# Threshold search of the top-k selection stage split into a bf16 pass over the upper bits and an fp32 pass over the lower bits

A Trainium2 kernel in raw Bass, reviewed for correctness before it was run.

## The reference

~~~python
import jax, jax.numpy as jnp
from jax import lax
import numpy as np
D_MODEL = 1024
BATCH = 1
SEQ = 1024
DEPTH = 2
HEAD_DIM = 64
N_HEADS = D_MODEL // HEAD_DIM
N_HEADS_A = N_HEADS // 2
N_HEADS_B = N_HEADS - N_HEADS_A
N_HEADS_C = N_HEADS
IDX_HEADS = 16
IDX_DIM = 64
TOPK_MAX = 256
DIL_PATTERNS = ((128, 1), (512, 4), (2048, 16))
Q_BLOCK = 128
D_FF = 2816
CONV_WIDTH = 3
P_DIM = 256
ROPE_THETA = 10000.0
EPS = 1e-6
N_EVEN = (DEPTH + 1) // 2
N_ODD = DEPTH // 2
EVEN_SPLITS = (N_HEADS_A * HEAD_DIM,) * 3 + (N_HEADS_A,) + (N_HEADS_B * HEAD_DIM,) * 3 + (IDX_HEADS * IDX_DIM, IDX_DIM, IDX_HEADS)
WIN_EVEN = int(sum(EVEN_SPLITS))
WIN_ODD = 3 * N_HEADS_C * HEAD_DIM
kernel_name = "fox_dsa_dilated_hybrid_trunk"
def rmsnorm(x, g):
    xf = x.astype(jnp.float32)
    y = xf * lax.rsqrt(jnp.mean(xf * xf, axis=-1, keepdims=True) + EPS)
    return (y * g.astype(jnp.float32)).astype(x.dtype)
def rope(x, pos):
    half = x.shape[-1] // 2
    inv_freq = ROPE_THETA ** (-jnp.arange(half, dtype=jnp.float32) / half)
    ang = pos.astype(jnp.float32)[:, None] * inv_freq[None, :]
    cos = jnp.cos(ang)[None, :, None, :]
    sin = jnp.sin(ang)[None, :, None, :]
    xf = x.astype(jnp.float32)
    x1, x2 = xf[..., :half], xf[..., half:]
    return jnp.concatenate([x1 * cos - x2 * sin, x2 * cos + x1 * sin], axis=-1).astype(x.dtype)
def fox_attention(q, k, v, log_f):
    B, S, H, D = q.shape
    scale = D ** -0.5
    c = jnp.cumsum(log_f, axis=1).transpose(0, 2, 1)
    kpos = jnp.arange(S)
    def block(i):
        t0 = i * Q_BLOCK
        qb = lax.dynamic_slice_in_dim(q, t0, Q_BLOCK, axis=1)
        cb = lax.dynamic_slice_in_dim(c, t0, Q_BLOCK, axis=2)
        s = jnp.einsum('bqhd,bkhd->bhqk', qb, k, preferred_element_type=jnp.float32) * scale
        s = s + cb[..., :, None] - c[..., None, :]
        qpos = t0 + jnp.arange(Q_BLOCK)
        causal = kpos[None, :] <= qpos[:, None]
        prob = jax.nn.softmax(jnp.where(causal[None, None], s, -jnp.inf), axis=-1)
        return jnp.einsum('bhqk,bkhd->bqhd', prob.astype(v.dtype), v)
    out = lax.map(block, jnp.arange(S // Q_BLOCK))
    return out.transpose(1, 0, 2, 3, 4).reshape(B, S, H, D)
def dsa_attention(q, k, v, q_idx, k_idx, w_idx, topk):
    B, S, H, D = q.shape
    scale = D ** -0.5
    kpos = jnp.arange(S)
    gather = jax.vmap(lambda arr, idx: arr[idx])
    def block(i):
        t0 = i * Q_BLOCK
        qpos = t0 + jnp.arange(Q_BLOCK)
        qi = lax.dynamic_slice_in_dim(q_idx, t0, Q_BLOCK, axis=1)
        wi = lax.dynamic_slice_in_dim(w_idx, t0, Q_BLOCK, axis=1).astype(jnp.float32)
        qb = lax.dynamic_slice_in_dim(q, t0, Q_BLOCK, axis=1)
        logits = jnp.einsum('bqhd,bkd->bqhk', qi, k_idx, preferred_element_type=jnp.float32)
        score = jnp.einsum('bqh,bqhk->bqk', wi, jax.nn.relu(logits))
        visible = kpos[None, :] <= qpos[:, None]
        score = jnp.where(visible[None], score, -jnp.inf)
        _, sel = lax.top_k(score, topk)
        valid = sel <= qpos[None, :, None]
        ks = gather(k, sel)
        vs = gather(v, sel)
        s = jnp.einsum('bqhd,bqkhd->bhqk', qb, ks, preferred_element_type=jnp.float32) * scale
        s = jnp.where(valid[:, None], s, -jnp.inf)
        prob = jax.nn.softmax(s, axis=-1)
        return jnp.einsum('bhqk,bqkhd->bqhd', prob.astype(v.dtype), vs)
    out = lax.map(block, jnp.arange(S // Q_BLOCK))
    return out.transpose(1, 0, 2, 3, 4).reshape(B, S, H, D)
def dilated_window(q, k, v, window, dil):
    B, S, H, D = q.shape
    span = window // dil
    unit = dil * Q_BLOCK
    s_pad = -(-S // unit) * unit
    n_chunk = s_pad // unit
    scale = D ** -0.5
    def to_sub(x):
        x = jnp.pad(x, ((0, 0), (0, s_pad - S), (0, 0), (0, 0)))
        x = x.reshape(B, s_pad // dil, dil, H, D).transpose(0, 2, 1, 3, 4)
        return x.reshape(B, dil, n_chunk, Q_BLOCK, H, D)
    def with_prev(x):
        prev = jnp.pad(x, ((0, 0), (0, 0), (1, 0), (0, 0), (0, 0), (0, 0)))[:, :, :-1]
        return jnp.concatenate([prev, x], axis=3)
    qs = to_sub(q)
    kk = with_prev(to_sub(k))
    vv = with_prev(to_sub(v))
    s = jnp.einsum('brcqhd,brckhd->brchqk', qs, kk, preferred_element_type=jnp.float32) * scale
    qi = jnp.arange(Q_BLOCK)[:, None]
    kj = jnp.arange(2 * Q_BLOCK)[None, :]
    dist = qi + Q_BLOCK - kj
    band = (dist >= 0) & (dist <= span)
    before_start = (jnp.arange(n_chunk) == 0)[:, None, None] & (kj < Q_BLOCK)[None]
    mask = band[None] & ~before_start
    s = jnp.where(mask[None, None, :, None], s, -jnp.inf)
    m = jnp.max(s, axis=-1, keepdims=True)
    e = jnp.exp(s - m)
    den = jnp.sum(e, axis=-1)
    o = jnp.einsum('brchqk,brckhd->brcqhd', e, vv.astype(jnp.float32)) / den.transpose(0, 1, 2, 4, 3)[..., None]
    lse = (m[..., 0] + jnp.log(den)).transpose(0, 1, 2, 4, 3)
    o = o.reshape(B, dil, s_pad // dil, H, D).transpose(0, 2, 1, 3, 4).reshape(B, s_pad, H, D)[:, :S]
    lse = lse.reshape(B, dil, s_pad // dil, H).transpose(0, 2, 1, 3).reshape(B, s_pad, H)[:, :S]
    return o, lse
def dilated_attention(q, k, v):
    outs, lses = [], []
    for window, dil in DIL_PATTERNS:
        o, lse = dilated_window(q, k, v, window, dil)
        outs.append(o)
        lses.append(lse)
    alpha = jax.nn.softmax(jnp.stack(lses, axis=0), axis=0)
    return jnp.einsum('pbsh,pbshd->bshd', alpha, jnp.stack(outs, axis=0)).astype(q.dtype)
def even_mixer(h, w_in, b_f, qn_a, kn_a, qn_b, kn_b, w_out):
    B, S, _ = h.shape
    pos = jnp.arange(S)
    topk = min(TOPK_MAX, S // 4)
    proj = h @ w_in
    cuts = [int(c) for c in np.cumsum(EVEN_SPLITS)[:-1]]
    qa, ka, va, fa, qb, kb, vb, qi, ki, wi = jnp.split(proj, cuts, axis=-1)
    heads = lambda t, n: t.reshape(B, S, n, HEAD_DIM)
    qa = rmsnorm(heads(qa, N_HEADS_A), qn_a)
    ka = rmsnorm(heads(ka, N_HEADS_A), kn_a)
    log_f = jax.nn.log_sigmoid(fa.astype(jnp.float32) + b_f.astype(jnp.float32))
    out_a = fox_attention(qa, ka, heads(va, N_HEADS_A), log_f)
    qb = rope(rmsnorm(heads(qb, N_HEADS_B), qn_b), pos)
    kb = rope(rmsnorm(heads(kb, N_HEADS_B), kn_b), pos)
    qi = rope(qi.reshape(B, S, IDX_HEADS, IDX_DIM), pos) * (IDX_DIM ** -0.5)
    ki = rope(ki[:, :, None, :], pos)[:, :, 0, :]
    wi = wi * (IDX_HEADS ** -0.5)
    out_b = dsa_attention(qb, kb, heads(vb, N_HEADS_B), qi, ki, wi, topk)
    merged = jnp.concatenate([out_a.reshape(B, S, -1), out_b.reshape(B, S, -1)], axis=-1)
    return merged @ w_out
def odd_mixer(h, w_in, qn_c, kn_c, w_out):
    B, S, _ = h.shape
    pos = jnp.arange(S)
    q, k, v = jnp.split(h @ w_in, 3, axis=-1)
    q = rope(rmsnorm(q.reshape(B, S, N_HEADS_C, HEAD_DIM), qn_c), pos)
    k = rope(rmsnorm(k.reshape(B, S, N_HEADS_C, HEAD_DIM), kn_c), pos)
    v = v.reshape(B, S, N_HEADS_C, HEAD_DIM)
    return dilated_attention(q, k, v).reshape(B, S, -1) @ w_out
def causal_dwconv(x, w, b):
    c = x.shape[-1]
    y = lax.conv_general_dilated(x, w[:, None, :].astype(x.dtype), window_strides=(1,),
                                 padding=[(CONV_WIDTH - 1, 0)],
                                 dimension_numbers=('NWC', 'WIO', 'NWC'),
                                 feature_group_count=c)
    return y + b
def conv_ffn(h, w_gate, w_up, conv_w, conv_b, w_down):
    g = causal_dwconv(h @ w_gate, conv_w, conv_b)
    return (jax.nn.gelu(g) * (h @ w_up)) @ w_down
def setup_inputs(seed: int = 0) -> dict:
    key = jax.random.key(seed)
    ks = jax.random.split(key, 24)
    f32 = jnp.float32
    nrm = lambda k, shape, sc: jax.random.normal(k, shape, f32) * sc
    gain = lambda k, shape: 1.0 + 0.05 * jax.random.normal(k, shape, f32)
    return {
        "x": nrm(ks[0], (BATCH, SEQ, D_MODEL), 1.0),
        "p": nrm(ks[1], (DEPTH, BATCH, SEQ, P_DIM), 1.0),
        "norm_mix": gain(ks[2], (DEPTH, D_MODEL)),
        "w_in_even": nrm(ks[3], (N_EVEN, D_MODEL, WIN_EVEN), D_MODEL ** -0.5),
        "b_forget": 3.0 + 0.5 * jax.random.normal(ks[4], (N_EVEN, N_HEADS_A), f32),
        "q_norm_a": gain(ks[5], (N_EVEN, HEAD_DIM)),
        "k_norm_a": gain(ks[6], (N_EVEN, HEAD_DIM)),
        "q_norm_b": gain(ks[7], (N_EVEN, HEAD_DIM)),
        "k_norm_b": gain(ks[8], (N_EVEN, HEAD_DIM)),
        "w_in_odd": nrm(ks[9], (N_ODD, D_MODEL, WIN_ODD), D_MODEL ** -0.5),
        "q_norm_c": gain(ks[10], (N_ODD, HEAD_DIM)),
        "k_norm_c": gain(ks[11], (N_ODD, HEAD_DIM)),
        "w_out": nrm(ks[12], (DEPTH, D_MODEL, D_MODEL), 0.5 * D_MODEL ** -0.5),
        "norm_ffn": gain(ks[13], (DEPTH, D_MODEL)),
        "w_gate": nrm(ks[14], (DEPTH, D_MODEL, D_FF), D_MODEL ** -0.5),
        "w_up": nrm(ks[15], (DEPTH, D_MODEL, D_FF), D_MODEL ** -0.5),
        "conv_w": nrm(ks[16], (DEPTH, CONV_WIDTH, D_FF), CONV_WIDTH ** -0.5),
        "conv_b": nrm(ks[17], (DEPTH, D_FF), 0.02),
        "w_down": nrm(ks[18], (DEPTH, D_FF, D_MODEL), 0.5 * D_FF ** -0.5),
        "norm_ple": gain(ks[19], (DEPTH, D_MODEL)),
        "w_ple_gate": nrm(ks[20], (DEPTH, D_MODEL, D_MODEL), D_MODEL ** -0.5),
        "w_ple_proj": nrm(ks[21], (DEPTH, P_DIM, D_MODEL), 0.5 * P_DIM ** -0.5),
    }
def reference(x, p, norm_mix, w_in_even, b_forget, q_norm_a, k_norm_a, q_norm_b, k_norm_b,
              w_in_odd, q_norm_c, k_norm_c, w_out, norm_ffn, w_gate, w_up, conv_w, conv_b,
              w_down, norm_ple, w_ple_gate, w_ple_proj):
    for i in range(DEPTH):
        h = rmsnorm(x, norm_mix[i])
        j = i // 2
        if i % 2 == 0:
            x = x + even_mixer(h, w_in_even[j], b_forget[j], q_norm_a[j], k_norm_a[j],
                               q_norm_b[j], k_norm_b[j], w_out[i])
        else:
            x = x + odd_mixer(h, w_in_odd[j], q_norm_c[j], k_norm_c[j], w_out[i])
        h = rmsnorm(x, norm_ffn[i])
        x = x + conv_ffn(h, w_gate[i], w_up[i], conv_w[i], conv_b[i], w_down[i])
        gate = jax.nn.sigmoid(rmsnorm(x, norm_ple[i]) @ w_ple_gate[i])
        x = x + gate * (p[i] @ w_ple_proj[i])
    return x
_drawn_inputs = setup_inputs
def setup_inputs(seed=0):
    import zlib
    import numpy as np
    out = dict(_drawn_inputs(seed))
    spreads = {}
    factors = {'norm_mix': 4.154,
     'q_norm_a': 8.0,
     'k_norm_a': 8.0,
     'q_norm_b': 8.0,
     'k_norm_b': 8.0,
     'q_norm_c': 8.0,
     'k_norm_c': 8.0,
     'conv_b': 6.852,
     'norm_ple': 8.0}
    for name, (base, spread) in spreads.items():
        noise = np.random.default_rng([zlib.crc32(name.encode()), seed]).standard_normal(out[name].shape)
        drawn = base * np.exp(spread * noise) if base else spread * noise
        out[name] = __import__('jax').numpy.asarray(drawn.astype(out[name].dtype))
    for name, factor in factors.items():
        out[name] = (out[name] * factor).astype(out[name].dtype)
    return out
~~~

## The kernel before

This version passed the check below.

Parts that the change does not touch are left out, as marked.

~~~python
from contextlib import ExitStack
import numpy as np
import concourse.bass as bass
from concourse import mybir
ALU = mybir.AluOpType
ACT = mybir.ActivationFunctionType
AX_X = mybir.AxisListType.X
F32 = mybir.dt.float32
F32R = mybir.dt.float32r
I32 = mybir.dt.int32
P = 128
D = 1024
SEQ = 1024
NT = SEQ // P
KD = D // P
HD = 64
FF = 2816
NFB = FF // P
PD = 256
IDXH = 16
TOPK = 256
TSEL = TOPK // P
EPS = 1e-6
NEG = -1e30
DIL = ((128, 1), (512, 4), (2048, 16))
SCALE = HD ** -0.5
QA, KA, VA, QB, KB_, VB, QI = (512 * n for n in range(7))
TAIL = 4096
F_AT, KI_AT, WI_AT = TAIL, TAIL + 8, TAIL + 72
TAILW = 88
EVEN_SRC = [0, 512, 1024, 1544, 2056, 2568, 3080, 3592]
def host_tables():
    half = HD // 2
    inv = (np.float32(10000.0) ** (-np.arange(half, dtype=np.float32) / np.float32(half))).astype(np.float32)
    ang = (np.arange(SEQ, dtype=np.float32)[:, None] * inv[None, :]).astype(np.float32)
    cos, sin = np.cos(ang), np.sin(ang)
    rope = np.stack([np.concatenate([cos, cos], 1), np.concatenate([-sin, sin], 1)]).astype(np.float32)
    dist = np.arange(P)[:, None] + (SEQ - P) - np.arange(SEQ)[None, :]
    causal = np.where(dist >= 0, 0.0, NEG).astype(np.float32)
    mult = np.zeros(dist.shape)
    for window, step in DIL:
        mult += (dist >= 0) & (dist <= window) & (dist % step == 0)
    dil = np.where(mult > 0, np.log(np.maximum(mult, 1)) / SCALE, NEG).astype(np.float32)
    square = np.stack([np.eye(P), np.triu(np.ones((P, P))), np.ones((P, P))]).astype(np.float32)
    bits = np.broadcast_to((1 << np.arange(30, -1, -1)).astype(np.int32), (P, 31))
    seen = (np.arange(P)[:, None] + P * np.arange(TSEL, NT)[None, :] + 1).astype(np.float32)
    return {"c_rope": rope, "c_mask": np.stack([causal, dil]), "c_square": square,
            "c_bits": np.ascontiguousarray(bits), "c_seen": seen}
def mm3(pe, out, a_hi, a_lo, b_hi, b_lo, start, stop):
    pe.matmul(out, a_hi, b_lo, start=start, stop=False)
    pe.matmul(out, a_lo, b_hi, start=False, stop=False)
    return pe.matmul(out, a_hi, b_hi, start=False, stop=stop)
class Stage:
    used = []
    def __init__(self, nc, name):
# ... lines 56 to 61 left out
    def sb(self, name, shape, dt=F32):
        return self.ctx.enter_context(self.nc.sbuf_tensor(f"{self.name}_{name}", shape, dt))
    def ps(self, name, shape, dt=F32):
        return self.ctx.enter_context(self.nc.psum_tensor(f"{self.name}_{name}", shape, dt))
    def sem(self, name):
        self.used.append(self.nc.alloc_semaphore(f"{self.name}_{name}"))
# ... lines 68 to 74 left out
def transpose_stage(nc, name, src, hi, lo, ident, kb, gain=None):
# ... lines 76 to 79 left out
    with Stage(nc, name) as st:
# ... lines 81 to 104 left out
        def _(act):
            if gain is not None:
                for t in range(NT):
                    if t:
                        act.wait_ge(squares, t)
                    act.activation(sq[:], src[:, t, :], ACT.Square, accum_out=ss[:, t:t + 1]).then_inc(squares, 1)
            for t in range(NT):
                for h in range(nbank):
# ... lines 113 to 116 left out
        def _(dve):
# ... lines 118 to 125 left out
            if gain is not None:
                dve.wait_ge(squares, NT)
                dve.tensor_scalar(ss[:], ss[:], 1.0 / width, EPS, ALU.mult, ALU.add).then_inc(mean, 1)
                dve.wait_ge(rstd_ready, 1)
                dve.wait_ge(gain_in, 16)
# ... lines 131 to 150 left out
def dense_stage(nc, name, hi, lo, pieces, strip_w, chunks=2, store=None, resid=None, stats=None,
                loop=0, tails=0, rstd_strips=()):
    S = len(pieces)
    kc = KD // chunks
    widths = [strip_w] * (S - 1) + [tails or strip_w]
    NB = 4
    stat_strips = stats.shape[2] * HD // strip_w if stats is not None else 0
    with Stage(nc, name) as st:
# ... lines 159 to 171 left out
        def strips(engine, body):
            if loop:
                with engine.Fori(0, loop) as i:
                    for b in range(2):
                        body(2 * i + b, b, strip_w, strip_w)
# ... lines 177 to 239 left out
        def _(dve):
# ... lines 241 to 245 left out
            def body(s, b, w, w_next):
                if w_next:
                    split(s + 1, 1 - b, w_next)
                for t in range(NT):
                    if resid is not None:
                        dve.wait_ge(filled, NT * s + t + 1)
                        cols = resid[:, t, bass.ds(s * strip_w, w)]
                        dve.tensor_tensor(cols, acc[:, t % NB, 0:w], cols, ALU.add).then_inc(bank_free, 1)
                    if stats is not None and (not isinstance(s, int) or s < stat_strips):
                        u = NT * s + t
# ... lines 256 to 259 left out
                        g = w // HD
                        dve.tensor_reduce(stats[:, t, bass.ds(s * (strip_w // HD), g)],
                                          sq[:, 0:g * HD].rearrange("p (g d) -> p g d", d=HD), AX_X, ALU.add).then_inc(summed, 1)
            if stats is not None:
                dve.sem_inc(squared, 2)
# ... lines 265 to 267 left out
        if stats is not None:
            @block.gpsimd
            def _(pool):
                g = strip_w // HD
                pool.memset(half[:], -0.5).then_inc(rstd_step, 1)
                for n, s in enumerate(rstd_strips):
                    part = stats[:, :, s * g:(s + 1) * g]
                    pool.wait_ge(summed, NT * (s + 1) + 1)
                    pool.tensor_scalar(part, part, 1.0 / HD, EPS, ALU.mult, ALU.add).then_inc(rstd_step, 1)
                    pool.wait_ge(rstd_step, 2 * n + 2)
                    pool.tensor_tensor(part, part, half[:], ALU.pow).then_inc(rstd_step, 1)
# ... lines 279 to 295 left out
def attention_stage(nc, name, proj, q_at, k_at, v_at, nh, rope, q_gain, k_gain, rstd, q_grp, k_grp,
                    masks, decay, merged, m_at, ident):
    AUG = 4 if decay is not None else 0
    with Stage(nc, name) as st:
# ... lines 300 to 335 left out
        LOOP = nh // 2 - 1
        ORDER = [3, 2, 1, 0, 4, 5, 6, 7]
        LONG = [sum(t >= 4 for t in ORDER[:i + 1]) for i in range(NT)]
        def heads(engine, body):
            with engine.Fori(0, LOOP) as j:
                for b in range(2):
                    body(2 * j + b, b, True)
# ... lines 343 to 345 left out
        def _(sp):
# ... lines 347 to 351 left out
            def load(h, b):
                for i, at in enumerate((q_at, k_at)):
                    sp.dma_start(raw[:, b, i, :, :],
                                 proj[:, bass.ds(h * HD + at, HD)].rearrange("(t p) c -> p t c", p=P)).then_inc(raw_in[b], 16)
            def dup(h, b):
                sp.wait_ge(lo_done, 4 * h + 4)
                for part in (kh, kl):
                    sp.dma_start(part[HD:P, b, :].bitcast(F32), part[0:HD, b, :].bitcast(F32)).then_inc(dup_in[b], 16)
            def load_v(h, b):
                sp.dma_start(v[:, b, :, :], proj[:, bass.ds(h * HD + v_at, HD)].rearrange("(t p) c -> p t c", p=P)).then_inc(v_in[b], 16)
            for b in range(2):
                load(b, b)
            load_v(0, 0)
            with sp.Fori(0, LOOP) as j:
                for b in range(2):
                    dup(2 * j + b, b)
# ... lines 368 to 378 left out
        def _(pool):
# ... lines 380 to 385 left out
            if rope is not None:
                half = HD // 2
                for i in range(2):
                    bc = lambda a, b: gains[:, i:i + 1, a:b].to_broadcast([P, NT, b - a])
                    link(pool.tensor_tensor(cos_g[:, i, :, :], cs[:, 0, :, :], bc(0, HD), ALU.mult))
                    link(pool.tensor_tensor(sin_g[:, i, :, 0:half], cs[:, 1, :, 0:half], bc(half, HD), ALU.mult))
# ... lines 392 to 395 left out
            def body(h, b, more):
# ... lines 397 to 403 left out
                for i, grp in enumerate((q_grp, k_grp)):
                    go(pool.tensor_tensor(xn[:, i, :, :], raw[:, b, i, :, :],
                                          rstd[:, :, bass.ds(h + grp, 1)].to_broadcast([P, NT, HD]), ALU.mult))
                settle()
                pool.sem_inc(raw_free, 1)
                pool.wait_ge(stage_free, 4 * h + 4)
                if rope is None:
                    for i in range(2):
                        go(pool.tensor_tensor(stage[:, b, i, :, 0:HD], xn[:, i, :, :],
                                              gains[:, i:i + 1, :].to_broadcast([P, NT, HD]), ALU.mult))
                        rows = decay[:, :, bass.ds(h * 2 + i, 1), :].rearrange("p t o c -> p t (o c)")
                        go(pool.tensor_copy(stage[:, b, i, :, HD:HD + AUG], rows))
                else:
# ... lines 417 to 421 left out
                    settle()
                    go(pool.tensor_tensor(stage[:, b, :, :, :].rearrange("p i t d -> p (i t) d"), flat(ra), flat(rb), ALU.add))
                settle()
                pool.sem_inc(stage_ready, 1)
            with pool.Fori(0, nh // 2) as j:
                for b in range(2):
                    body(2 * j + b, b, True)
# ... lines 429 to 431 left out
        def _(act):
            def hi_part(h, b, n):
                i, half = n // 2, n % 2
                act.wait_ge(turned, 4 * h + n + 1)
                cols = slice(half * 512, half * 512 + 512)
                if AUG:
                    act.activation((qaug, kaug)[i][HD:HD + AUG, b, cols], ps_t[HD:HD + AUG, :], ACT.Copy)
                act.activation((q2, kh)[i][0:HD, b, cols], ps_t[0:HD, :], ACT.Copy).then_inc(hi_done, 1)
            def exps(u, i):
                keys = (ORDER[i] + 1) * P
                act.wait_ge(max_done, u + 1)
                act.activation(p[:, i % 2, 0:keys], ps_s[:, i % 2, 0:keys], ACT.Exp, bias=nmax[:, i % 2:i % 2 + 1], scale=-1.0,
                               accum_out=den[:, i % 4:i % 4 + 1]).then_inc(exp_done, 1)
            def body(h, b, more):
                for i, t in enumerate(ORDER):
# ... lines 447 to 465 left out
        def _(dve):
            def lo_part(h, b, n):
                i, half = n // 2, n % 2
                cols = slice(half * 512, half * 512 + 512)
                dve.wait_ge(hi_done, 4 * h + n + 1)
                if i == 0:
                    dve.tensor_tensor(q2[HD:P, b, cols], ps_t[0:HD, :], q2[0:HD, b, cols].bitcast(F32), ALU.subtract).then_inc(lo_done, 1)
                else:
                    dve.tensor_tensor(kl[0:HD, b, cols], ps_t[0:HD, :], kh[0:HD, b, cols].bitcast(F32), ALU.subtract).then_inc(lo_done, 1)
            def row_max(u, i):
                t = ORDER[i]
                dve.wait_ge(s_done, u + 1)
                dve.sem_inc(seen, 1)
                s = ps_s[:, i % 2, 0:(t + 1) * P]
                dve.tensor_tensor_reduce(s, s, masks[t], -SCALE, 1e38, ALU.add, ALU.min,
                                         nmax[:, i % 2:i % 2 + 1]).then_inc(max_done, 1)
            def normalise(h, i):
# ... lines 483 to 485 left out
                dve.wait_ge(rden_ready, u + 1)
                dve.tensor_scalar(merged[:, ORDER[i], bass.ds(h * HD + m_at, HD)], ps_o[:, 0:HD], rden[:, i % 2:i % 2 + 1],
                                  None, ALU.mult).then_inc(norm_done, 1)
            def body(h, b, more):
# ... lines 490 to 507 left out
        def _(pe):
# ... lines 509 to 531 left out
            def head_ready(h, b):
                pe.wait_ge(dup_in[b], (h - b) * 16 + 32)
            def values(h, b, i):
                t = ORDER[i]
                pe.wait_ge(ea_done, h * NT + (i + 2))
# ... lines 537 to 542 left out
            def body(h, b, more):
                pe.wait_ge(v_in[b], (h - b) * 8 + 16)
                for i, t in enumerate(ORDER):
# ... lines 546 to 558 left out
                    elif more:
                        if i + 2 == NT:
                            head_ready(h + 1, 1 - b)
                        logits(i + 2 - NT, 1 - b)
                    values(h, b, i)
                    if i < 4 and more:
                        turn(h + 1, 1 - b, i)
# ... lines 566 to 575 left out
def decay_stage(nc, name, proj, b_forget, square, decay, nh):
    with Stage(nc, name) as st:
# ... lines 578 to 593 left out
        def _(dve):
# ... lines 595 to 599 left out
            dve.wait_ge(loaded, 32)
            link(dve.tensor_tensor(f[:], f[:], bias[:].to_broadcast([P, NT, nh]), ALU.add))
            dve.wait_ge(astep, 3)
            link(dve.scalar_tensor_tensor(lf[:], f[:], 0.0, a[:], ALU.min, ALU.subtract))
# ... lines 604 to 630 left out
SELW = sel_at(NT)
NSEL = NT - TSEL
def indexer_stage(nc, name, proj, rope, score, ident):
    T0 = TSEL
    QW = NSEL * P
    with Stage(nc, name) as st:
        cs = st.sb("cs", [P, 2, NT, HD])
        ki = st.sb("ki", [P, NT, HD])
        wi = st.sb("wi", [P, NT, IDXH])
        raw = st.sb("raw", [P, 2, NSEL, HD])
        ra = st.sb("ra", [P, NT, HD])
        rb = st.sb("rb", [P, NT, HD])
# ... lines 643 to 656 left out
        LOOP = IDXH // 2 - 1
        SC = HD ** -0.5 * IDXH ** -0.5
        def heads(engine, body):
            with engine.Fori(0, LOOP) as j:
                for b in range(2):
                    body(2 * j + b, b, True)
# ... lines 663 to 665 left out
        def _(sp):
# ... lines 667 to 671 left out
            def load(h, b):
                sp.dma_start(raw[:, b, :, :], proj[T0 * P:SEQ, bass.ds(h * HD + QI, HD)].rearrange("(t p) c -> p t c", p=P)).then_inc(raw_in[b], 16)
            load(0, 0)
            load(1, 1)
            sp.wait_ge(lo_done, 2)
            for part in (kh, kl):
                sp.dma_start(part[HD:P, :].bitcast(F32), part[0:HD, :].bitcast(F32)).then_inc(dup_in, 16)
            with sp.Fori(0, LOOP) as j:
                for b in range(2):
                    sp.wait_ge(raw_free, 2 * j + b + 1)
# ... lines 682 to 684 left out
        def _(pool):
            half = HD // 2
            def rotate(dst, x, t0, n, before):
                pool.tensor_tensor(ra[:, 0:n, :], x, cs[:, 0, t0:t0 + n, :], ALU.mult).then_inc(pool_step, 1)
                pool.tensor_tensor(rb[:, 0:n, 0:half], x[:, :, half:HD], cs[:, 1, t0:t0 + n, 0:half], ALU.mult).then_inc(pool_step, 1)
                pool.tensor_tensor(rb[:, 0:n, half:HD], x[:, :, 0:half], cs[:, 1, t0:t0 + n, half:HD], ALU.mult).then_inc(pool_step, 1)
                before(3)
                pool.tensor_tensor(dst, ra[:, 0:n, :], rb[:, 0:n, :], ALU.add).then_inc(pool_step, 1)
                before(4)
            pool.memset(score[:], 0.0).then_inc(zeroed, 1)
            pool.wait_ge(tab_in, 64)
            rotate(stage[:, 1, :, :], ki[:], 0, NT, lambda k: pool.wait_ge(pool_step, k))
            pool.sem_inc(stage_ready, 1)
            with pool.Fori(0, IDXH // 2) as j:
                for b in range(2):
                    h = 2 * j + b
                    pool.wait_ge(raw_in[b], (h - b) * 8 + 16)
                    pool.wait_ge(stage_free, h + 1)
                    rotate(stage[:, b, 0:NSEL, :], raw[:, b, :, :], T0, NSEL,
                           lambda k: pool.wait_ge(pool_step, h * 4 + (4 + k)))
                    pool.sem_inc(raw_free, 1)
                    pool.sem_inc(stage_ready, 1)
        halves = [(0, 4), (4, NSEL)]
        @block.scalar
        def _(act):
            def hi_part(h, b, n):
                lo_t, hi_t = halves[n]
                act.wait_ge(turned, h * 2 + (3 + n))
                act.activation(q2[0:HD, b, lo_t * P:hi_t * P], ps_t[0:HD, n, 0:(hi_t - lo_t) * P], ACT.Copy).then_inc(hi_done, 1)
            def body(h, b, more):
                for t in range(T0, NT):
                    u = h * NSEL + (t - T0)
                    act.wait_ge(s_done, u + 1)
                    act.wait_ge(acc_done, u + 1)
# ... lines 719 to 728 left out
        def _(dve):
            def lo_part(h, b, n):
                lo_t, hi_t = halves[n]
                dve.wait_ge(hi_done, h * 2 + (3 + n))
                dve.tensor_tensor(q2[HD:P, b, lo_t * P:hi_t * P], ps_t[0:HD, n, 0:(hi_t - lo_t) * P],
                                  q2[0:HD, b, lo_t * P:hi_t * P].bitcast(F32), ALU.subtract).then_inc(lo_done, 1)
            def body(h, b, more):
                for t in range(T0, NT):
                    u = h * NSEL + (t - T0)
                    cols = score[:, sel_at(t):sel_at(t + 1)]
                    dve.wait_ge(relu_done, u + 1)
                    dve.sem_inc(s_free, 1)
                    dve.scalar_tensor_tensor(cols, r[:, t % 2, 0:(t + 1) * P], wi[:, t, bass.ds(h, 1)], cols,
                                             ALU.mult, ALU.add).then_inc(acc_done, 1)
                    if t - T0 < 2 and more:
                        lo_part(h + 1, 1 - b, t - T0)
# ... lines 745 to 756 left out
        def _(pe):
            def turn(h, b, n):
                lo_t, hi_t = halves[n]
                if n == 0:
                    pe.wait_ge(stage_ready, h + 2)
                pe.wait_ge(lo_done, h * 2 + (1 + n))
                pe.sem_inc(seen, 1)
                for k in range(lo_t, hi_t):
                    mm = pe.transpose(ps_t[0:HD, n, (k - lo_t) * P:(k - lo_t + 1) * P], stage[:, b, k, :], ident)
                mm.then_inc(turned, 1)
                if n == 1:
                    pe.wait_ge(turned, h * 2 + 4)
                    pe.sem_inc(stage_free, 1)
            def body(h, b, more):
                pe.wait_ge(lo_done, h * 2 + 4)
                for t in range(T0, NT):
                    u = h * NSEL + (t - T0)
                    pe.wait_ge(s_free, u + 1)
                    for at in range(0, (t + 1) * P, 512):
                        end = min(at + 512, (t + 1) * P)
                        q = q2[:, b, (t - T0) * P:(t - T0 + 1) * P]
                        pe.matmul(ps_s[:, t % 2, at:end], q, kl[:, at:end], start=True, stop=False)
                        mm = pe.matmul(ps_s[:, t % 2, at:end], q, kh[:, at:end], start=False, stop=True)
                    mm.then_inc(s_done, 1)
                    if t - T0 < 2 and more:
                        turn(h + 1, 1 - b, t - T0)
            pe.sem_inc(s_free, 2)
            pe.wait_ge(stage_ready, 1)
            for n in range(2):
                for k in range(4):
                    mm = pe.transpose(ps_t[0:HD, n, k * P:(k + 1) * P], stage[:, 1, n * 4 + k, :], ident)
                mm.then_inc(turned, 1)
            pe.wait_ge(turned, 2)
            pe.sem_inc(stage_free, 2)
            for n in range(2):
                turn(0, 0, n)
            pe.wait_ge(dup_in, 32)
            heads(pe, body)
def select_stage(nc, name, score, bits, seen, causal, y):
    with Stage(nc, name) as st:
        thr = st.sb("thr", [P, NSEL], I32)
        cand = st.sb("cand", [P, NSEL], I32)
        cnt = st.sb("cnt", [P, NSEL])
        ok = st.sb("ok", [P, NSEL], I32)
        sign = st.sb("sign", [P, NSEL])
        want = st.sb("want", [P, NSEL])
        tmp = st.sb("tmp", [P, NSEL])
        junk = st.sb("junk", [P, SELW])
        eq = st.sb("eq", [P, SEQ])
        zeros = st.sb("zeros", [P, SEQ])
        step = st.sem("step")
        block = st.block()
        tiles = [(t, slice(sel_at(t), sel_at(t + 1)), t - TSEL) for t in range(TSEL, NT)]
        @block.vector
        def _(dve):
            n = [0]
            def link(ins):
                ins.then_inc(step, 1)
                n[0] += 1
                dve.wait_ge(step, n[0])
            def tick(ins):
                ins.then_inc(step, 1)
                n[0] += 1
            link(dve.memset(zeros[:], 0.0))
            link(dve.memset(thr[:], 0))
            for t, cols, i in tiles:
                diag = slice(cols.stop - P, cols.stop)
                link(dve.tensor_tensor(score[:, diag], score[:, diag], causal[:, SEQ - P:SEQ], ALU.add))
                tick(dve.tensor_scalar(junk[:, cols], score[:, cols], 0.0, 0.0, ALU.is_ge, ALU.add, accum_out=cnt[:, i:i + 1]))
            dve.wait_ge(step, n[0])
            link(dve.tensor_scalar(tmp[:], cnt[:], float(TOPK), None, ALU.is_ge))
            link(dve.tensor_scalar(sign[:], tmp[:], 2.0, -1.0, ALU.mult, ALU.add))
            link(dve.tensor_scalar(want[:], seen, -1.0, float(2 * TOPK - 1), ALU.mult, ALU.add))
            link(dve.tensor_tensor(want[:], want[:], tmp[:], ALU.mult))
            link(dve.scalar_tensor_tensor(want[:], seen, float(TOPK - 1), want[:], ALU.subtract, ALU.add))
            for t, cols, i in tiles:
                diag = slice(cols.stop - P, cols.stop)
                link(dve.tensor_scalar(y[:, cols], score[:, cols], sign[:, i:i + 1], None, ALU.mult))
                link(dve.scalar_tensor_tensor(y[:, diag], causal[:, SEQ - P:SEQ], 4.0, y[:, diag], ALU.mult, ALU.add))
            before = n[0]
            per_bit = 4 + NSEL
            with dve.Fori(0, 31) as bit:
                dve.tensor_tensor(cand[:], thr[:], bits[:, bass.ds(bit, 1)].to_broadcast([P, NSEL]), ALU.bitwise_or).then_inc(step, 1)
                dve.wait_ge(step, bit * per_bit + (before + 1))
                for t, cols, i in tiles:
                    dve.tensor_scalar(junk[:, cols], y[:, cols], cand[:, i:i + 1].bitcast(F32), 0.0, ALU.is_ge, ALU.add,
                                      accum_out=cnt[:, i:i + 1]).then_inc(step, 1)
                dve.wait_ge(step, bit * per_bit + (before + 1 + NSEL))
                dve.tensor_tensor(ok[:], cnt[:], want[:], ALU.is_ge).then_inc(step, 1)
                dve.wait_ge(step, bit * per_bit + (before + 2 + NSEL))
                dve.tensor_tensor(ok[:], ok[:], bits[:, bass.ds(bit, 1)].to_broadcast([P, NSEL]), ALU.mult).then_inc(step, 1)
                dve.wait_ge(step, bit * per_bit + (before + 3 + NSEL))
                dve.tensor_tensor(thr[:], thr[:], ok[:], ALU.bitwise_or).then_inc(step, 1)
                dve.wait_ge(step, bit * per_bit + (before + 4 + NSEL))
            n[0] = before + 31 * per_bit
            link(dve.tensor_tensor(sign[:], sign[:], thr[:].bitcast(F32), ALU.mult))
            for t, cols, i in tiles:
                w = (t + 1) * P
                g, s, level = y[:, cols], score[:, cols], sign[:, i:i + 1]
                tick(dve.tensor_scalar(g, s, level, 0.0, ALU.is_gt, ALU.add, accum_out=cnt[:, i:i + 1]))
                link(dve.tensor_scalar(eq[:, 0:w], s, level, None, ALU.is_equal))
                link(dve.tensor_scalar(tmp[:, i:i + 1], cnt[:, i:i + 1], -1.0, float(TOPK), ALU.mult, ALU.add))
                link(dve.tensor_tensor_scan(junk[:, 0:w], eq[:, 0:w], zeros[:, 0:w], 0.0, ALU.add, ALU.add))
                link(dve.scalar_tensor_tensor(junk[:, 0:w], junk[:, 0:w], tmp[:, i:i + 1], eq[:, 0:w], ALU.is_le, ALU.mult))
                link(dve.tensor_tensor(g, g, junk[:, 0:w], ALU.add))
                link(dve.tensor_scalar(s, g, 1.0, -NEG, ALU.subtract, ALU.mult))
def ffn_stage(nc, name, hi, lo, w_gate, w_up, w_down, conv_w, conv_b, x, ident):
    NG = NFB // 2
    with Stage(nc, name) as st:
        cw4 = st.sb("cw4", [4 * NFB, P])
        cw = st.sb("cw", [P, 4, NFB])
        raw = [st.sb(f"raw_{n}", [P, 2, 1024]) for n in "gud"]
        w_hi = [st.sb(f"w_hi_{n}", [P, 2, 1024], F32R) for n in "gud"]
        w_lo = [st.sb(f"w_lo_{n}", [P, 2, 1024], F32R) for n in "gud"]
        g = st.sb("g", [P, 2 + SEQ])
        c = st.sb("c", [P, 2, 512])
        act_f = st.sb("act_f", [P, 2, 512])
        a_hi = st.sb("a_hi", [P, 2, SEQ], F32R)
        a_lo = st.sb("a_lo", [P, 2, SEQ], F32R)
        ps_gu = st.ps("gu", [P, 2, 2, 512])
        ps_d = st.ps("d", [P, 4, 512])
        cw_in, cw_t, ready = st.sem("cw_in"), st.sem("cw_t"), st.sem("ready")
        raw_in = [[st.sem(f"raw_in_{n}{b}") for b in range(2)] for n in "gud"]
        w_hi_done, w_lo_done = st.sem("w_hi_done"), st.sem("w_lo_done")
        (gu_done, g_in, base_done, conv1, conv_done, gelu_done, prod_done, hi_done, lo_done, unit_free, down_done,
         added, group_done) = (st.sem(n) for n in ("gu_done", "g_in", "base_done", "conv1", "conv_done", "gelu_done", "prod_done",
                                       "hi_done", "lo_done", "unit_free", "down_done", "added", "group_done"))
        block = st.block()
        @block.sync
        def _(sp):
            sp.dma_start(cw4[0:3 * NFB, :], conv_w.rearrange("c (b p) -> (c b) p", p=P)).then_inc(cw_in, 16)
            sp.dma_start(cw4[3 * NFB:4 * NFB, :], conv_b.rearrange("(b p) -> b p", p=P)).then_inc(cw_in, 16)
            def load_gu(blk, b):
                for n, w in enumerate((w_gate, w_up)):
                    sp.dma_start(raw[n][:, b, :].rearrange("p (k n) -> p k n", n=P),
                                 w[:, bass.ds(blk * P, P)].rearrange("(k p) n -> p k n", p=P)).then_inc(raw_in[n][b], 16)
            def load_down(blk, b):
                sp.dma_start(raw[2][:, b, :], w_down[bass.ds(blk * P, P), :]).then_inc(raw_in[2][b], 16)
            for b in range(2):
                load_gu(b, b)
            for b in range(2):
                load_down(b, b)
            with sp.Fori(0, NG - 1) as i:
                for b in range(2):
                    sp.wait_ge(w_lo_done, i * 6 + (2 * b + 2))
# ... lines 902 to 906 left out
        def _(act):
# ... lines 908 to 915 left out
            def unit(grp, b, half):
                u = 4 * grp + (2 * b + half)
                cols = slice(half * 512, half * 512 + 512)
                blk = 2 * grp + b
                act.wait_ge(gu_done, u + 1)
                if half == 0:
                    act.wait_ge(conv_done, 4 * grp + (2 * b + 1))
                act.activation(g[:, 2 + half * 512:514 + half * 512], ps_gu[:, half, 0, :], ACT.Copy).then_inc(g_in, 1)
                act.activation(c[:, half, :], ps_gu[:, half, 0, :], ACT.Identity, bias=cw[:, 3, bass.ds(blk, 1)],
                               scale=cw[:, 2, bass.ds(blk, 1)]).then_inc(base_done, 1)
                act.wait_ge(conv_done, u + 2)
                act.activation(act_f[:, half, :], c[:, half, :], ACT.Gelu_apprx_tanh).then_inc(gelu_done, 1)
                act.wait_ge(prod_done, u + 1)
                act.sem_inc(unit_free, 1)
                act.wait_ge(group_done, grp + 1)
                act.activation(a_hi[:, b, cols], act_f[:, half, :], ACT.Copy).then_inc(hi_done, 1)
            def body(grp, last):
                for b in range(2):
# ... lines 934 to 944 left out
            act.wait_ge(ready, 2)
            with act.Fori(0, NG - 1) as i:
                body(i, False)
            body(NG - 1, True)
        @block.vector
        def _(dve):
# ... lines 951 to 954 left out
            def unit(grp, b, half):
                u = 4 * grp + (2 * b + half)
                cols = slice(half * 512, half * 512 + 512)
                blk = 2 * grp + b
                at = 2 + half * 512
                dve.wait_ge(base_done, u + 1)
                dve.scalar_tensor_tensor(c[:, half, :], g[:, at - 1:at + 511], cw[:, 1, bass.ds(blk, 1)], c[:, half, :],
                                         ALU.mult, ALU.add).then_inc(conv1, 1)
                dve.wait_ge(conv1, u + 1)
                dve.scalar_tensor_tensor(c[:, half, :], g[:, at - 2:at + 510], cw[:, 0, bass.ds(blk, 1)], c[:, half, :],
                                         ALU.mult, ALU.add).then_inc(conv_done, 1)
                dve.wait_ge(gelu_done, u + 1)
                dve.tensor_tensor(act_f[:, half, :], act_f[:, half, :], ps_gu[:, half, 1, :], ALU.mult).then_inc(prod_done, 1)
                dve.wait_ge(hi_done, u + 1)
                dve.tensor_tensor(a_lo[:, b, cols], act_f[:, half, :], a_hi[:, b, cols].bitcast(F32), ALU.subtract).then_inc(lo_done, 1)
            def body(grp, last):
                for b in range(2):
# ... lines 972 to 976 left out
                for t in range(NT):
                    for n in range(2):
                        dve.wait_ge(down_done, grp * 16 + (2 * t + n + 1))
                        cols = x[:, t, n * 512:(n + 1) * 512]
                        dve.tensor_tensor(cols, ps_d[:, (2 * t + n) % 4, :], cols, ALU.add).then_inc(added, 1)
                if not last:
                    for b in range(2):
# ... lines 984 to 990 left out
            dve.wait_ge(ready, 2)
            with dve.Fori(0, NG - 1) as i:
                body(i, False)
            body(NG - 1, True)
        @block.tensor
        def _(pe):
            def body(grp):
                for b in range(2):
                    for half in range(2):
                        u = 4 * grp + (2 * b + half)
                        cols = slice(half * 512, half * 512 + 512)
                        if half == 0:
                            pe.wait_ge(w_lo_done, grp * 6 + (2 * b + 2))
                        pe.wait_ge(unit_free, u + 1)
                        for n in range(2):
                            for k in range(KD):
                                mm = mm3(pe, ps_gu[:, half, n, :], w_hi[n][:, b, k * P:(k + 1) * P], w_lo[n][:, b, k * P:(k + 1) * P],
                                         hi[:, k, cols], lo[:, k, cols], k == 0, k == KD - 1)
                        mm.then_inc(gu_done, 1)
                pe.wait_ge(w_lo_done, grp * 6 + 6)
# ... lines 1011 to 1029 left out
            pe.sem_inc(group_done, 1)
            with pe.Fori(0, NG) as i:
                body(i)
def ple_stage(nc, name, hi, lo, p_hi, p_lo, w_gate, w_proj, x):
    KP = PD // P
    KA_ = KD + KP
    CH = KA_ // 2
    with Stage(nc, name) as st:
# ... lines 1038 to 1070 left out
        def _(dve):
# ... lines 1072 to 1077 left out
            for u in range(2 * NT):
                s, t = u // NT, u % NT
                cols = x[:, t, s * 512:(s + 1) * 512]
                dve.wait_ge(sig_done, u + 1)
                dve.tensor_tensor(sg[:, u % 2, :], sg[:, u % 2, :], ps_p[:, u % 4, :], ALU.mult).then_inc(prod_done, 1)
                dve.wait_ge(prod_done, u + 1)
                dve.tensor_tensor(cols, cols, sg[:, u % 2, :], ALU.add).then_inc(added, 1)
        @block.tensor
        def _(pe):
# ... lines 1087 to 1110 left out
def trunk(nc, a, out, until=None):
    tiles = lambda ap: ap.rearrange("(t p) c -> p t c", p=P)
    proj = nc.dram_tensor("proj", (SEQ, TAIL + TAILW), F32, kind="Internal").ap()
    Stage.used.clear()
    with Stage(nc, "k") as top:
        x = top.sb("x", [P, NT, D])
        square = top.sb("square", [P, 3, P])
        ident = square[:, 0, :]
        load_stage(nc, "load", [(x[:], tiles(a["x"][0])), (square[:], a["c_square"].rearrange("s p c -> p s c"))])
        for layer in range(2):
            L = f"l{layer}"
            even = layer == 0
            with Stage(nc, L + "mix") as mix:
# ... lines 1124 to 1141 left out
                with Stage(nc, L + "m") as ms:
                    merged = ms.sb("merged", [P, NT, D])
                    with Stage(nc, L + "att") as at:
# ... lines 1145 to 1147 left out
                        if even:
# ... lines 1149 to 1153 left out
                            if until == L + "fox":
                                load_stage(nc, "o", [(tiles(out[0])[:, :, 0:512], merged[:, :, 0:512])])
                                return
                            score = at.sb("score", [P, SELW])
                            indexer_stage(nc, L + "idx", proj, a["c_rope"], score, ident)
                            with Stage(nc, L + "sel") as ss:
                                y = ss.sb("y", [P, SELW])
                                bits = ss.sb("bits", [P, 31], I32)
                                seen = ss.sb("seen", [P, NSEL])
                                load_stage(nc, L + "bits", [(bits[:], a["c_bits"]), (seen[:], a["c_seen"])])
                                select_stage(nc, L + "sel", score, bits, seen[:], mask, y)
                            masks = sliding[:TSEL] + [score[:, sel_at(t):sel_at(t + 1)] for t in range(TSEL, NT)]
                            attention_stage(nc, L + "dsa", proj, QB, KB_, VB, 8, a["c_rope"], a["q_norm_b"][0], a["k_norm_b"][0],
# ... lines 1167 to 1170 left out
                    if until == L + "mix":
                        load_stage(nc, "o", [(tiles(out[0]), merged[:])])
                        return
                    hi = ms.sb("hi", [P, KD, SEQ], F32R)
# ... lines 1175 to 1190 left out
            with Stage(nc, L + "ple") as hs:
                p_hi = hs.sb("p_hi", [P, PD // P, SEQ], F32R)
                p_lo = hs.sb("p_lo", [P, PD // P, SEQ], F32R)
                with Stage(nc, L + "p") as ps_:
                    ptile = ps_.sb("tile", [P, NT, PD])
                    load_stage(nc, L + "pl", [(ptile[:], tiles(a["p"][layer, 0]))])
                    transpose_stage(nc, L + "pt", ptile, p_hi, p_lo, ident, PD // P)
                hi = hs.sb("hi", [P, KD, SEQ], F32R)
# ... lines 1199 to 1201 left out
            if until == L:
                break
        load_stage(nc, "store", [(tiles(out[0]), x[:])])
NAMES = ["x", "p", "norm_mix", "w_in_even", "b_forget", "q_norm_a", "k_norm_a", "q_norm_b", "k_norm_b",
         "w_in_odd", "q_norm_c", "k_norm_c", "w_out", "norm_ffn", "w_gate", "w_up", "conv_w", "conv_b",
         "w_down", "norm_ple", "w_ple_gate", "w_ple_proj"]
def kernel(**inputs):
# ... lines 1209 to 1213 left out
    aps = {n[3:]: nc.dram_tensor(n, v.shape, mybir.dt.from_np(v.dtype), kind="ExternalInput").ap() for n, v in arrays.items()}
    out = nc.dram_tensor("out", (1, SEQ, D), F32, kind="ExternalOutput").ap()
# ... lines 1216 to 1219 left out
~~~

## The change

The selection stage finds each row's 256th score by building the threshold bit by bit, counting in every step how many values reach a candidate. While the upper 15 bits are decided, the candidate's low 16 bits are zero, so only the upper half of each fp32 value matters. The change copies those upper halves once into a dense bf16 buffer and counts on it for bits 30 to 16, where the Vector engine can work on 16-bit data. It then returns to the fp32 values for bits 15 to 0, so the threshold stays exact.

~~~diff
--- before.py
+++ after.py
@@ -6,8 +6,9 @@
 ACT = mybir.ActivationFunctionType
 AX_X = mybir.AxisListType.X
 F32 = mybir.dt.float32
 F32R = mybir.dt.float32r
+BF16 = mybir.dt.bfloat16
 I32 = mybir.dt.int32
 P = 128
 D = 1024
 SEQ = 1024
@@ -803,8 +804,10 @@
         tmp = st.sb("tmp", [P, NSEL])
         junk = st.sb("junk", [P, SELW])
         eq = st.sb("eq", [P, SEQ])
         zeros = st.sb("zeros", [P, SEQ])
+        y_top = st.sb("y_top", [P, SELW], BF16)
+        junk_top = st.sb("junk_top", [P, SELW], BF16)
         step = st.sem("step")
         block = st.block()
         tiles = [(t, slice(sel_at(t), sel_at(t + 1)), t - TSEL) for t in range(TSEL, NT)]
         @block.vector
@@ -832,24 +835,30 @@
             for t, cols, i in tiles:
                 diag = slice(cols.stop - P, cols.stop)
                 link(dve.tensor_scalar(y[:, cols], score[:, cols], sign[:, i:i + 1], None, ALU.mult))
                 link(dve.scalar_tensor_tensor(y[:, diag], causal[:, SEQ - P:SEQ], 4.0, y[:, diag], ALU.mult, ALU.add))
-            before = n[0]
+            halves = y[:].bitcast(BF16).rearrange("p (n h) -> p n h", h=2)
+            link(dve.tensor_copy(y_top[:], halves[:, :, 1]))
             per_bit = 4 + NSEL
-            with dve.Fori(0, 31) as bit:
-                dve.tensor_tensor(cand[:], thr[:], bits[:, bass.ds(bit, 1)].to_broadcast([P, NSEL]), ALU.bitwise_or).then_inc(step, 1)
-                dve.wait_ge(step, bit * per_bit + (before + 1))
-                for t, cols, i in tiles:
-                    dve.tensor_scalar(junk[:, cols], y[:, cols], cand[:, i:i + 1].bitcast(F32), 0.0, ALU.is_ge, ALU.add,
-                                      accum_out=cnt[:, i:i + 1]).then_inc(step, 1)
-                dve.wait_ge(step, bit * per_bit + (before + 1 + NSEL))
-                dve.tensor_tensor(ok[:], cnt[:], want[:], ALU.is_ge).then_inc(step, 1)
-                dve.wait_ge(step, bit * per_bit + (before + 2 + NSEL))
-                dve.tensor_tensor(ok[:], ok[:], bits[:, bass.ds(bit, 1)].to_broadcast([P, NSEL]), ALU.mult).then_inc(step, 1)
-                dve.wait_ge(step, bit * per_bit + (before + 3 + NSEL))
-                dve.tensor_tensor(thr[:], thr[:], ok[:], ALU.bitwise_or).then_inc(step, 1)
-                dve.wait_ge(step, bit * per_bit + (before + 4 + NSEL))
-            n[0] = before + 31 * per_bit
+            def search(first, count, values, out):
+                before = n[0]
+                with dve.Fori(0, count) as k:
+                    bit = bits[:, bass.ds(k + first, 1)].to_broadcast([P, NSEL])
+                    dve.tensor_tensor(cand[:], thr[:], bit, ALU.bitwise_or).then_inc(step, 1)
+                    dve.wait_ge(step, k * per_bit + (before + 1))
+                    for t, cols, i in tiles:
+                        dve.tensor_scalar(out[:, cols], values[:, cols], cand[:, i:i + 1].bitcast(F32), 0.0, ALU.is_ge, ALU.add,
+                                          accum_out=cnt[:, i:i + 1]).then_inc(step, 1)
+                    dve.wait_ge(step, k * per_bit + (before + 1 + NSEL))
+                    dve.tensor_tensor(ok[:], cnt[:], want[:], ALU.is_ge).then_inc(step, 1)
+                    dve.wait_ge(step, k * per_bit + (before + 2 + NSEL))
+                    dve.tensor_tensor(ok[:], ok[:], bit, ALU.mult).then_inc(step, 1)
+                    dve.wait_ge(step, k * per_bit + (before + 3 + NSEL))
+                    dve.tensor_tensor(thr[:], thr[:], ok[:], ALU.bitwise_or).then_inc(step, 1)
+                    dve.wait_ge(step, k * per_bit + (before + 4 + NSEL))
+                n[0] += count * per_bit
+            search(0, 15, y_top, junk_top)
+            search(15, 16, y, junk)
             link(dve.tensor_tensor(sign[:], sign[:], thr[:].bitcast(F32), ALU.mult))
             for t, cols, i in tiles:
                 w = (t + 1) * P
                 g, s, level = y[:, cols], score[:, cols], sign[:, i:i + 1]
~~~

## The check

The check is the build for the chip, then a run in the instruction-level simulator with its race detector on. The run must end, and the outputs must be finite and agree with the reference within bounds. The ways it can end:

A. it passes
B. a data race: two accesses to the same memory (SBUF, PSUM or DRAM) that nothing orders, a PSUM bank conflict among them
C. a semaphore race: a wait that different increments can meet, or an increment or clear that is not ordered with a wait and can change what the wait sees
D. deadlock or hang: instructions wait on each other for ever, whether the build finds the cycle, the simulator stops, or the run times out
E. NaN or inf turns up in an output or on the way
F. wrong values: finite, but they differ from the reference by more than the check allows
G. a read of memory that was never written or still holds another tile's data, or an access out of bounds
H. the build refuses the kernel: no space, an operand or instruction that the hardware rules do not allow, or a check of the builder such as low-precision accumulation
I. the chip stops the program with an error

## The review, before the run

**Numerics of the truncated compare.** In the first pass `cand` is `thr | bit` with bits 30 to 16 only, so its low 16 bits are zero and it is strictly positive.
- For a non-negative `y`, the order of floats is the order of bit patterns. So `y >= cand` holds exactly when the upper half of `y` reaches the upper half of `cand`.
- For a negative `y`, the truncated value is negative or -0.0, and neither reaches a positive candidate.
- The counts are therefore identical to the old ones, and so is `thr`.
- Masked entries end at -5e30 (sign +1) or -3e30 (sign -1). They stay finite, and their upper halves are finite bf16 numbers.
- No candidate that is inf or NaN can be reached, since `want` is at least 2 and no value comes near 1e38.

**Which half is read.** `halves[:, :, 1]` is the second 16-bit element of each little-endian word, so it is sign, exponent and the top 7 mantissa bits. The bf16-to-bf16 copy is exact. The low halves, which could look like NaN, are never read.

**Bit index.** `c_bits` holds 31 columns, with column 0 = 2^30.
- `search(0, 15, ...)` uses columns 0 to 14, which are bits 30 to 16.
- `search(15, 16, ...)` uses columns 15 to 30, which are bits 15 to 0.
- There is no gap or overlap, and the last index 30 is in bounds.

**Semaphore `step`.** One trip adds 1 (cand) + 6 (counts) + 3 (ok, ok, thr) = 10 = `per_bit`.
- The waits stand at `before` + 1, 7, 8, 9 and 10, plus `k * 10`.
- `n[0] += count * per_bit` adds 150 and then 160, which together are the old 310.
- The second call takes `before` after the first has updated `n[0]`. The copy's own increment is counted by `link` before the first call.
- All increments and waits are on the Vector engine. The six counts are awaited as a full total, as before.

**Ordering of buffers.**
- `y_top` is written once under `link`, so its completion is awaited before the first count. The last write of `y` was linked too.
- `junk_top` tiles are disjoint within a trip. The wait for `before + 1 + NSEL` orders their rewriting in the next trip.
- `junk` was last written by the sign counts, which `dve.wait_ge(step, n[0])` closes.
- `cnt`, `ok`, `cand` and `thr` keep their old waits, and the first loop ends with its last `thr` write awaited.

**Unwritten memory.** The tile slices are contiguous from `sel_at(TSEL)` to `SELW`, and every column of `y` is written before the copy. So all of `y_top` is defined.

**Space.** `SELW` is 128 * 33 = 4224, so the two bf16 buffers add 16.5 KiB per partition.
- The stage's own large buffers become `junk` 16.5, `eq` and `zeros` 8, and the new 16.5 KiB. The caller's `y` adds another 16.5 KiB, which makes about 58 KiB.
- The DSA attention stage, which already fits, runs over the same outer buffers. Its visible tiles (two-deep raw, stage, q2, kh, kl, p and the rope tables) come to roughly 70 KiB.
- The Trainium skill's SBUF page gives about 208 KiB usable per partition. `x`, `merged`, `score` and the masks leave enough room.

**Operands.** The fp32 pointer scalar beside a bf16 stream is legal. The Trainium skill's page on DVE scalar operands says that the engine converts a scalar at its own dtype. The 0/1 output is exact in bf16. The count goes to `cnt`, which is F32, so no sum is kept in low precision and counts up to 1024 stay exact.

**Reused `bit` pattern.** It is built inside the loop from `k + first` and read by two instructions of the same trip, while the loop variable does not change. `ffn_stage` already reuses `blk` in this way.

**Least trusted place.** `y[:].bitcast(BF16)` is the only visible bitcast that changes the element size, so the builder must double the last dimension before the rearrange. A second, smaller doubt is a builder check on `accum_out` beside a bf16 output. The accumulator's destination is fp32, so such a check has no ground here.

Chances: A 88%, B 1%, C 1%, D 1%, E 1%, F 3%, G 1%, H 4%, I 0%.
Forecast: A

## The result

The version passed the check.

## Which parts matter

Each of these was run through the same check:

- the change without its part at lines 836 to 851 (from `before = n[0]`) of the kernel before: passed the check

## Why

The change keeps the steps of the old search, splits its loop into two calls, and gives the first 15 trips bf16 values to compare and a bf16 output. It passed, so the points below are explanations read from the code, not repairs of a failure.

**Values.** In the first pass `cand` is `thr | bit` with bits 30 to 16 only, so its low 16 bits are zero. For non-negative `y`, dropping the low 16 bits cannot move a value across such a candidate. A negative `y` stays negative, or becomes -0.0, and reaches no positive candidate. Every count, and so `thr`, equals that of the old loop.

This rests on two choices:
- `halves[:, :, 1]` takes the upper half of each word. With index 0 the buffer would hold low mantissa bits read as bf16, and the counts would be meaningless. Not run.
- `search(0, 15, y_top, junk_top)` stops after bit 16, and `search(15, 16, y, junk)` starts at bit 15. With 16 trips in the first call and the second starting at bit 14, bit 15 would be tested only against values that have lost it. It could be refused wrongly, and `thr` would then come out too low. Not run.

**Ordering on `step`.** Before the search there are 2 + 12 + 5 + 12 = 31 increments, and the linked copy makes 32.
- The first call therefore has `before` = 32. Its last wait is 14 * 10 + 42 = 182, and `n[0] += count * per_bit` also gives 182.
- The second call starts from 182. Its first wait is 183, its last is 15 * 10 + 192 = 342, and `n[0]` is 342.
- The tail then continues from the true total.

`before = n[0]` is read inside `search`. Had it been read once outside, the second call's early waits (33, 39 and so on) would already have been met at 182. Its instructions would then have run on without waiting for each other. Not run.

**Buffers.** `link(dve.tensor_copy(y_top[:], halves[:, :, 1]))` waits for the copy before any count reads `y_top`. The write of `y` before it is linked as well. `junk_top` is a separate output, so counting does not overwrite the values still to be compared. The wait at `before + 1 + NSEL` closes all six counts before `cnt` is read and before the next trip writes `junk_top` and `cnt` again.

**Counts.** The output of each compare is 0 or 1, exact in bf16. The sum goes to `cnt`, declared `st.sb("cnt", [P, NSEL])`, which is fp32. The compare scalar stays `cand[:, i:i + 1].bitcast(F32)`, so the candidate is not rounded to bf16.

**Space and the builder.** The two new tiles take 2 * 4224 * 2 bytes, or 16.5 KiB per partition. The build accepted them, together with the bitcast to a narrower type and `accum_out` beside a bf16 output.

**What the run with a part left out shows.** Without the part from `before = n[0]`, the old fp32 loop runs and the new tiles are only allocated. That also passed. It shows that the extra tiles fit and do no harm unused, and that the rewritten search is not needed for a pass.

**What is not settled.** No run isolates the bf16 copy from the split into two calls. Nothing printed gives a time, so any gain in speed is unknown. The exact equality of `thr` in both versions is derived here; about values, the check shows that the outputs are finite and lie within its bounds.

## On a chip

No run on a chip is shown, so results there and any gain in time are open. On speed, the Trainium skill's SBUF page excludes the `tensor_scalar` form that also writes out its accumulator from the 2-port fast modes, and every count in `search` is of that form.

## The review in hindsight

The forecast was right. Two steps decided it. The first showed that truncation cannot change a `>=` compare against a positive candidate whose low 16 bits are zero. The second followed `step` through both calls, with 150 and then 160 added and `before` read again in between.

The place named as least trusted, `y[:].bitcast(BF16)` followed by the rearrange, was accepted by the build and gave values within the bounds. The smaller doubt, `accum_out` beside a bf16 output, is closed by the same run.

One part of the argument is weaker than it sounds. The space check speaks of the attention stage's "visible tiles" at "roughly 70 KiB", yet their allocations stand in lines left out, and the sizes were inferred from how the tiles are sliced. The sentence that `x`, `merged`, `score` and the masks "leave enough room" was not added up either. The passing build settles the matter; the estimate did not.

## What to carry to other kernels

When a bitwise search compares narrowed values, check that the narrowing truncates and does not round, that every candidate of that pass is positive and zero in the dropped bits, and that the next pass starts at the first dropped bit. When a loop with counted waits is turned into a function called twice, check that its base count is read anew on each call and that the total is advanced by trips times increments per trip. Before expecting speed from a 16-bit buffer, check that the exact form of the instruction, accumulator output included, has the fast mode.
